# A change to a kernel

A Trainium2 kernel in raw Bass. Each change is traced through the code before it is run; then its result is given, and at the end why.

## The inputs

From the reference program:

~~~python
D_MODEL = 1024
BATCH = 1
SEQ = 1024
DEPTH = 1
N_ATTN_HEADS = 8
HEAD_DIM = 64
ATTN_WIDTH = N_ATTN_HEADS * HEAD_DIM
CONV_GROUPS = 8
CONV_WIDTH = 512
CONV_K = 3
D_FF = 4 * D_MODEL
PLE_DIM = 256
Q_BLOCK = 128
EPS = 1e-6
SPLIT_SIZES = (ATTN_WIDTH, ATTN_WIDTH, ATTN_WIDTH, CONV_WIDTH, CONV_WIDTH, CONV_WIDTH, D_MODEL, D_MODEL)
SPLIT_POINTS = tuple(int(v) for v in np.cumsum(SPLIT_SIZES)[:-1])
D_IN = sum(SPLIT_SIZES)
DEPTH_2 = 2
N_MEM = 256
BLOCK_Q = 128
MIX_WIDTH = D_MODEL
MEM_WIDTH = D_MODEL // 4
MAIN_WIDTH = MIX_WIDTH - MEM_WIDTH
MEM_HEADS = 4
MEM_DIM = MEM_WIDTH // MEM_HEADS
MLA_V = 64
MLA_HEADS = MAIN_WIDTH // MLA_V
MLA_NOPE = 64
MLA_ROPE = 32
MLA_QK = MLA_NOPE + MLA_ROPE
Q_LORA = 384
KV_LORA = 256
ROPE_THETA = 10000.0
MAX_POS_OFFSET = 4096
FOX_DIM = 64
FOX_HEADS = MAIN_WIDTH // FOX_DIM
N_A = (DEPTH_2 + 1) // 2
N_B = DEPTH_2 // 2
A_IN = Q_LORA + KV_LORA + MLA_ROPE + MEM_WIDTH + MIX_WIDTH
_drawn_inputs = setup_inputs
def setup_inputs(seed=0):
    out = dict(first_inputs(seed))
    for name, value in second_inputs(seed + 1).items():
        if name != "x":
            out[name + "_2"] = value
    return out
def setup_inputs(seed=0):
    import zlib
    import numpy as np
    out = dict(_drawn_inputs(seed))
    spreads = {}
    factors = {'g_ple': 8.0,
     'norm_pre_2': 5.145,
     'norm_post_2': 7.744,
     'mem_norm_2': 8.0,
     'q_norm_a_2': 8.0,
     'kv_norm_a_2': 8.0}
    for name, (base, spread) in spreads.items():
        noise = np.random.default_rng([zlib.crc32(name.encode()), seed]).standard_normal(out[name].shape)
        drawn = base * np.exp(spread * noise) if base else spread * noise
        out[name] = __import__('jax').numpy.asarray(drawn.astype(out[name].dtype))
    for name, factor in factors.items():
        out[name] = (out[name] * factor).astype(out[name].dtype)
    return out
~~~

## The kernel

This version passes the check below. Parts that the changes do not touch are left out, as marked.

~~~python
from contextlib import ExitStack
import numpy as np
import concourse.bass as bass
from concourse import mybir
F32 = mybir.dt.float32
F32R = mybir.dt.float32r
I32 = mybir.dt.int32
ALU = mybir.AluOpType
ACT = mybir.ActivationFunctionType
AX = mybir.AxisListType
P = 128
S = 1024
D = 1024
KT = D // P
HALF = 512
N_MEM = 256
# ... lines 17 to 19 left out
FF = 4 * D
FF_CHUNK = 256
# ... lines 22 to 29 left out
C_ID, C_ONE, C_TRI, C_REST = 0, 128, 256, 384
# ... lines 31 to 35 left out
V_PRE, V_POST, V_MLP, V_POSTMLP, V_PLE = 0, 8, 16, 24, 32
# ... lines 37 to 47 left out
class Tally:
    def __init__(self):
        self.counts = {}
    def now(self, what):
        return self.counts.get(what if isinstance(what, str) else id(what), 0)
    def take(self, what, k=1):
        before = self.now(what)
        self.counts[what if isinstance(what, str) else id(what)] = before + k
        return before
    def next(self, what, k=1):
        return self.take(what, k) + k
def program(nc, wall, vecs, consts, xt, pt, memt, pos, spill_x, spill_o, spill_out, spill_gate, out):
    ctx = ExitStack()
    def sb(name, shape, dt):
        return ctx.enter_context(nc.sbuf_tensor(name, shape, dt))
    def sem(name):
        return ctx.enter_context(nc.semaphore(name))
# ... lines 65 to 70 left out
    zero_r = sb("zero_r", [P, P], F32R)
# ... lines 72 to 75 left out
    with nc.sbuf_tensor("xold_t", [P, KT, S], F32) as xold_t, nc.sbuf_tensor("z_t", [P, KT, S], F32) as z_t:
# ... lines 77 to 84 left out
    rt, rs = (small[:, 0:8], small[:, 32:40]), small[:, 8:16]
    nm, rsum, rinv = (small[:, a:a + 4] for a in (20, 24, 28))
    region = nc.sbuf_base
    def at(unit, name, shape, dt, extra=0):
        with ExitStack() as s:
            if unit or extra:
                s.enter_context(nc.sbuf_tensor(name + "_below", [P, unit * UNIT // 4 + extra // 4], F32))
            t = s.enter_context(nc.sbuf_tensor(name, shape, dt))
        return t
    assert region + UNITS * UNIT <= nc.sbuf_usable_end, (region, nc.sbuf_usable_end)
    gate_t = z_t
    ident, ones = con[:, C_ID:C_ID + P], con[:, C_ONE:C_ONE + P]
# ... lines 97 to 103 stand in the diff
    vs = [(at(u, f"v_h{u}", [P, 8, P], F32R), at(u + 1, f"v_l{u}", [P, 8, P], F32R)) for u in (6, 16)]
    vts = [at(u, f"vt{u}", [P, S], F32) for u in (6, 16)]
    op = at(0, "op", [P, 2, S], F32R)
    op_h, op_l = op[:, 0, :], op[:, 1, :]
    zb = [at(18 + i, f"zb{i}", [P, 2, HALF], F32) for i in range(3)]
    pw_l = [at(18 + i, f"pw_l{i}", [P, 2, HALF], F32R) for i in range(3)]
    eb = [at(21 + i, f"eb{i}", [P, 2, HALF], F32) for i in range(3)]
    sp_l = [at(21 + i, f"sp_l{i}", [P, 2, HALF], F32R) for i in range(3)]
    sp_h = [at(24 + i, f"sp_h{i}", [P, 2, HALF], F32R) for i in range(2)]
    pw_h = at(26, "pw_h", [P, 2, HALF], F32R)
# ... lines 114 to 125 left out
    p_t = at(16, "p_t", [P, 2, S], F32)
    p_h, p_l = at(18, "p_h", [P, 2, S], F32R), at(20, "p_l", [P, 2, S], F32R)
    pg = at(22, "pg", [P, S], F32)
# ... lines 129 to 134 stand in the diff
    vm_l = [at(19 + 2 * i, f"vm_l{i}", [P, 2, 2 * P], F32R, 2048) for i in range(2)]
    prob = [[at(16, "prob00", [P, S], F32), at(17, "prob01", [P, S], F32)],
            [at(22, "prob10", [P, S], F32), at(23, "prob11", [P, S], F32)]]
    pt_h = [at(24 + i, f"pt_h{i}", [P, HALF], F32R) for i in range(2)]
    pt_l = [at(24 + i, f"pt_l{i}", [P, HALF], F32R, 2048) for i in range(2)]
# ... lines 140 to 144 left out
    ka_h, ka_l = at(5, "ka_h", [P, S], F32R), at(6, "ka_l", [P, S], F32R)
    kvf = at(7, "kvf", [P, S], F32)
    va_h, va_l = at(15, "va_h", [P, 8, 64], F32R), at(15, "va_l", [P, 8, 64], F32R, 2048)
# ... lines 148 to 154 stand in the diff
    fvt = at(0, "fvt", [P, S], F32)
    a_base, a_head, b_all = at(1, "a_base", [P, S], F32), at(2, "a_head", [P, S], F32R), at(3, "b_all", [P, S], F32R)
# ... lines 157 to 161 left out
    aux = ctx.enter_context(nc.psum_tensor("aux", [P, 2, HALF], F32))
    row = aux[:, :, :].rearrange("p a b -> p (a b)")
    ob = ctx.enter_context(nc.psum_tensor("ob", [P, 2, HALF], F32))
    init_in, p_in, m_in, pos_in, xold_in = map(sem, ("init_in", "p_in", "m_in", "pos_in", "xold_in"))
    x_in = [sem(f"x_in{k}") for k in range(KT)]
    raw_in, out_in = [sem(f"raw_in{i}") for i in range(2)], [sem(f"out_in{i}") for i in range(4)]
    ot_out, spill_done, end_out = map(sem, ("ot_out", "spill_done", "end_out"))
    w_high, w_split, slab_begun, work_done = map(sem, ("w_high", "w_split", "slab_begun", "work_done"))
    work_free = [sem(f"work_free{i}") for i in range(2)]
# ... lines 171 to 177 stand in the diff
    tri_done, d_ready, pwh_ready, pwl_ready = map(sem, ("tri_done", "d_ready", "pwh_ready", "pwl_ready"))
    av_done, oh_ready, o_ready = map(sem, ("av_done", "oh_ready", "o_ready"))
    abs_ready, ea_ready, pw_ready, rest_done = map(sem, ("abs_ready", "ea_ready", "pw_ready", "rest_done"))
    z_done, z_free, piece_done, piece_free = map(sem, ("z_done", "z_free", "piece_done", "piece_free"))
    op_left, o_in = map(sem, ("op_left", "o_in"))
    nm_ready, pn_ready, pt_done = map(sem, ("nm_ready", "pn_ready", "pt_done"))
    pth_ready, ptl_ready, oa_done, oa_taken = map(sem, ("pth_ready", "ptl_ready", "oa_done", "oa_taken"))
    table_ready, sin_ready, qn_ready, rope_ready = map(sem, ("table_ready", "sin_ready", "qn_ready", "rope_ready"))
    row_done = sem("row_done")
    ahead_ready, fox_ready = map(sem, ("ahead_ready", "fox_ready"))
    gate_out, gate_in = [sem(f"gate_out{i}") for i in range(2)], sem("gate_in")
    silu_ready = sem("silu_ready")
    block = ctx.enter_context(nc.Block())
    def barrier(eng, t, me):
        eng.drain().then_inc(me, 1)
        n = t.next("end")
        eng.wait_ge(act_end, n)
        eng.wait_ge(dve_end, n)
    SB_UNITS = []
    for pair in range(SB_PAIRS):
        for chunk in range(2):
            for kb in range(4 * chunk + 3, -1, -1):
                first = min(max(kb * P - chunk * HALF, 0), HALF - 256)
                SB_UNITS.append((pair, chunk, kb, first, HALF - first))
# ... lines 202 to 234 left out
    def _(sp):
        sp.dma_start(con[:], consts).then_inc(init_in, 16)
        sp.dma_start(vec[:], vecs).then_inc(init_in, 16)
        for k in range(KT):
            sp.dma_start(x_t[:, k, :], xt[k * P:(k + 1) * P, :]).then_inc(x_in[k], 16)
# ... lines 240 to 248 left out
        for k in range(KT):
            sp.wait_ge(final_ready, k + 1)
            sp.dma_start(out[k * P:(k + 1) * P, :], x_t[:, k, :]).then_inc(end_out, 16)
        sp.wait_ge(end_out, 16 * KT)
    @block.gpsimd
    def _(pool):
        def split(s, slab_words):
# ... lines 256 to 259 left out
            pool.tensor_tensor(wh[:, s, :, :], raw[:, s, :, :], ones.unsqueeze(1).broadcast_to([P, KT, P]), ALU.mult).then_inc(w_high, 1)
# ... lines 261 to 271 left out
    def _(pe):
# ... lines 273 to 285 left out
        def proj(w, sl, ks, rh, rl, n=S, ready=None):
            halves = [(a, min(a + HALF, n)) for a in range(0, n, HALF)]
# ... lines 288 to 298 left out
        def product(ks, rh, rl, n=S, ready=None, sl=None):
            sl = slab() if sl is None else sl
# ... lines 301 to 303 left out
        def transposes(src, n):
            w, slot = work()
            for j in range(n):
# ... lines 307 to 337 stand in the diff
        pe.wait_ge(init_in, 32)
        pe.wait_ge(const_ready, 1)
        norm_stats(KT, S)
        ready = norm_tiles(KT)
        def sb_project(piece, pair):
            if piece == "vt":
                evacuated(t.now("work") - 1)
# ... lines 345 to 347 left out
        def sb_part(step):
# ... lines 349 to 356 left out
            for k in range(a, b):
                if piece == "vt":
                    m = pe.transpose(ps[:, PIECE_SLOT, k * P:(k + 1) * P], vts[pair % 2][:, k * P:(k + 1) * P], ident)
# ... lines 360 to 369 left out
        def logits(u):
            pair, chunk, kb, first, n = SB_UNITS[u]
# ... lines 372 to 382 left out
        def suffix(u, tri):
            first, n = SB_UNITS[u][3:]
# ... lines 385 to 393 left out
        def av(u):
            pair, chunk, kb, first, n = SB_UNITS[u]
            pe.wait_ge(pwl_ready, u + 1)
            if first_of_chunk(u):
                if t.now("chunks") > 0:
                    pe.wait_ge(o_ready, t.now("chunks"))
# ... lines 400 to 443 left out
        t.take(tile_split, CONV_TILES)
        def from_split(ktiles):
            base = t.take(tile_split, ktiles)
            return lambda i: pe.wait_ge(tile_split, base + i + 1)
        ready = from_split(KT)
        with_sums(lambda m: product(range(KT), hh, hl, ready=ready if m == 0 else None))
        norm_row(S)
        split_ready = norm_tiles(KT)
        def ready(k):
            square_sums(k, KT, S)
            split_ready(k)
        nch = FF // FF_CHUNK
        for c in range(nch + 1):
            if c < nch:
# ... lines 458 to 460 left out
                if c == 0:
                    norm_row(S)
            if c > 0:
                b = t.take(tile_split, 2)
                for q in range(2):
                    sl = slab()
# ... lines 467 to 477 stand in the diff
        for q in range(2):
            sl = slab()
            for m in range(4):
                product([2 * m, 2 * m + 1], p_h, p_l, sl=sl, ready=ready)
                ready = None
# ... lines 483 to 493 stand in the diff
        for layer in range(2):
            for j in range(2):
                product(range(KT), m_h, m_l, n=N_MEM, ready=ready)
                ready = None
                if not row_made:
                    norm_row(S)
                    row_made = True
            for j in range(2):
                w = product(range(KT), m_h, m_l, n=N_MEM)
                evacuated(w)
                transposes(mv, 2)
        ready = norm_tiles(KT)
        def attend(heads, pieces, project, q_of, k_of, v_of, rows, keys_of, causal, bias=None):
            def scores(n, qi):
# ... lines 508 to 514 left out
                if bias:
                    if qi == 0:
                        pe.wait_ge(ahead_ready, t.next(ahead_ready))
                    parts.append((bias[0][:, q0:q0 + P], bias[1], P))
                for a, b in widths(keys):
# ... lines 520 to 523 left out
                    if masked:
                        m = pe.matmul(ps[:, slot, b - 256:b], id_r[:, :], neg_r[:, qi, :], start=False, stop=True,
                                      skip_group_check=True)
                m.then_inc(work_done, 1)
            def turn(n, j):
                if j == 0:
                    pe.wait_ge(pn_ready, t.next(pn_ready, 2))
# ... lines 531 to 556 left out
            for now, before, piece, following in attention_steps(heads, pieces):
# ... lines 558 to 562 left out
                for i in range(2):
                    if now is not None:
                        scores(now, i)
# ... lines 566 to 573 left out
        def memory_attention(layer, ready):
            product(range(KT), hh, hl, ready=ready)
            product(range(KT), hh, hl)
            attend(4, MEMORY[layer], lambda piece, group: product(range(KT), hh, hl),
                   lambda h: [q[:, h % 2, :] for q in pads[h // 2]], lambda h: (km_h[layer][:, h // 2, :], km_l[layer][:, h // 2, :]),
                   lambda h, kb: (vm_h[layer][:, kb, h * 64:h * 64 + 64], vm_l[layer][:, kb, h * 64:h * 64 + 64]),
                   P, lambda c: N_MEM, False)
# ... lines 581 to 583 left out
        def output():
            ready = from_split(KT)
            with_sums(lambda m: product(range(KT), y_h, y_l, ready=ready if m == 0 else None))
# ... lines 587 to 596 stand in the diff
        product(range(KT), hh, hl)
        norm_row(S)
        readykv = norm_tiles(2)
        product(range(KT), hh, hl)
        state = {}
        def latent_piece(piece, h):
# ... lines 603 to 605 left out
            elif piece == "kv":
# ... lines 607 to 612 left out
        evacuated(t.now("work") - 1)
# ... lines 614 to 616 left out
        norm_stats(KT, S)
        ready = norm_tiles(KT)
# ... lines 619 to 638 left out
    def _(act):
        t = Tally()
        def work():
            w = t.take("work")
            act.wait_ge(work_done, w + 1)
            return w, w % 2
        def skip(n=1):
            t.take("work", n)
        def evacuated(w):
            act.wait_ge(work_free[w % 2], w // 2 + 1)
        def chain(ins):
            ins.then_inc(act_chain, 1)
            act.wait_ge(act_chain, t.next(act_chain))
        def copy(out_, in_, scale=1.0):
            return act.activation(out_, in_, ACT.Copy, scale=scale)
        def take_out(dst, func=ACT.Copy, n=S, **kw):
            w, slot = work()
            act.activation(dst, ps[:, slot, 0:n], func, **kw).then_inc(work_free[slot], 1)
            return w
        def square(src, n=S):
            i = t.take(sq_used)
# ... lines 660 to 667 stand in the diff
                if ready:
                    ready(k)
                square(src[:, k, :], n)
            roots(n, d)
        def take_out_with_square(dst):
            w, slot = work()
            square(ps[:, slot, :])
            copy(dst, ps[:, slot, :]).then_inc(work_free[slot], 1)
        def norm_tiles(ktiles, n, dst, between=None):
            for k in range(ktiles):
                act.wait_ge(nt_ready, t.next(nt_ready))
                copy(dst[:, k, :], nt[k % 2][:, 0:n]).then_inc(nh_ready, 1)
                if between:
                    between(k)
        def updated():
            base = t.take(upd_ready, KT)
            return lambda i: act.wait_ge(upd_ready, base + i + 1)
# ... lines 685 to 689 left out
        norm_stats(x_t, KT, S, D, lambda k: act.wait_ge(x_in[k], 16))
# ... lines 691 to 706 left out
        for step in range(NU + 4):
# ... lines 708 to 738 left out
            if 0 <= done < NU and SB_UNITS[done][2] == 0:
# ... lines 740 to 745 left out
                copy(op_h[HI, cols], ob[0:64, 1, :]).then_inc(oh_ready, 1)
# ... lines 747 to 771 left out
        act.wait_ge(work_done, t.now("work"))
        act.wait_ge(tile_ready, base + KT)
        act.dma_start(x_t[:, :, :], xt.rearrange("(k p) s -> p k s", p=P)).then_inc(xold_in, 16)
# ... lines 775 to 780 left out
        for k in range(KT):
            updated_tile(k)
            square(x_t[:, k, :])
            act.activation(hh[:, k, :], x_t[:, k, :], ACT.Identity, scale=vcol(V_MLP + k)).then_inc(nh_ready, 1)
        roots(S, D)
        nch = FF // FF_CHUNK
        for c in range(nch + 1):
            if c < nch:
                for j in range(2):
                    w = t.take("work")
                    evacuated(w)
                    chain(act.activation(ff[:, :], fr[:, :], ACT.Square))
                    copy(f_h[c % 2][:, j, :], ff[:, :]).then_inc(high_ready, 1)
            if c == 1:
                for m in range(KT):
                    take_out(y_t[:, m, :])
            elif 1 < c < nch:
                skip(KT)
            elif c == nch:
                for m in range(KT):
                    w = t.take("work")
                    evacuated(w)
                    square(y_t[:, m, :])
        act.dma_start(p_t[:, :, :], pt.rearrange("(k p) s -> p k s", p=P)).then_inc(p_in, 16)
        roots(S, D)
        act.wait_ge(p_in, 16)
        for k in range(2):
            copy(p_h[:, k, :], p_t[:, k, :]).then_inc(high_ready, 1)
        norm_stats(x_t, KT, S, D, updated())
# ... lines 810 to 830 stand in the diff
        norm_tiles(KT, N_MEM, m_h)
        def memory_out(i):
            layer, j = i // 4, i % 2
            if i % 4 < 2:
                w, slot = work()
                copy(km_h[layer][:, j, :], ps[:, slot, 0:N_MEM]).then_inc(high_ready, 1)
            else:
                take_out(mv[:, :], n=N_MEM)
                w, slot = work()
                copy(vm_h[layer][:, :, j * P:(j + 1) * P], ps[:, slot, 0:N_MEM].rearrange("p (k f) -> p k f", k=2)).then_inc(high_ready, 1)
        norm_tiles(KT, S, hh, memory_out)
        def attend(heads, pieces, project, keys_of, tile_of):
            def turned():
                g = t.take("pt")
                act.wait_ge(pt_done, g + 1)
                copy(pt_h[g % 2][:, :], aux[:, g % 2, :]).then_inc(pth_ready, 1)
            for now, before, piece, following in attention_steps(heads, pieces):
                groups = keys_of(before % 4) // 256 if before is not None else 0
                for i in range(2):
                    if i < groups:
                        turned()
                    if now is not None:
                        keys = keys_of(now % 4)
                        w = t.take("work")
                        j = (2 * now + i) % 4
                        act.wait_ge(nm_ready, t.next(nm_ready))
# ... lines 857 to 862 left out
                if before is not None:
# ... lines 864 to 867 left out
                    if c == 0 and h % 2 == 0:
                        if t.now(ot_out) > 0:
                            act.wait_ge(ot_out, t.now(ot_out))
                    copy(ot[rows, c * 256:(c + 1) * 256], ob[0:64, o % 2, 0:256]).then_inc(oa_taken, 1)
                    if c == 3 and h % 2 == 1:
                        act.wait_ge(oa_taken, t.now("oa"))
                        act.dma_start(spill_out[tile_of(h // 2)], ot[:, :]).then_inc(ot_out, 16)
# ... lines 875 to 893 left out
        def gates_from_dram():
            for i in range(2):
                act.wait_ge(gate_out[i], 8 * t.now("gates"))
            act.dma_start(gate_t[:, :, :], spill_gate.rearrange("k p s -> p k s")).then_inc(gate_in, 16)
        def gates_and_output(gates_here):
            barrier(act, t, act_end)
            act.wait_ge(ot_out, t.now(ot_out))
# ... lines 901 to 905 left out
            def residual():
                act.wait_ge(spill_done, spilled[0])
                act.dma_start(xold_t[:, :, :], spill_x).then_inc(xold_in, 16)
# ... lines 909 to 949 left out
        act.activation(trig[HI, :], ang[1][HI, :], ACT.Sin).then_inc(sin_ready, 1)
# ... lines 951 to 962 left out
        def latent_piece(piece, h):
            if piece == "q":
                w, slot = work()
                copy(qf[LO, :], ps[LO, slot, :], SCALE_MLA).then_inc(qn_ready, 1)
                act.wait_ge(rope_ready, t.next(rope_ready))
# ... lines 968 to 979 left out
        ready = updated()
# ... lines 981 to 1010 left out
    def _(dve):
        t = Tally()
        def work():
            w = t.take("work")
            dve.wait_ge(work_done, w + 1)
            return w, w % 2
        def skip(n=1):
            t.take("work", n)
        def evacuated(w):
            dve.wait_ge(work_free[w % 2], w // 2 + 1)
        def link(ins):
            ins.then_inc(dve_chain, 1)
            return t.next(dve_chain)
        def chain(ins):
            dve.wait_ge(dve_chain, link(ins))
        def low(dst, src, hi):
            return dve.tensor_tensor(dst, src, hi.bitcast(F32), ALU.subtract)
        def low_out(dst, hi, slot_src, slot):
            dve.wait_ge(high_ready, t.next(high_ready))
# ... lines 1030 to 1040 stand in the diff
                if k < ktiles:
                    if k >= 2:
                        dve.wait_ge(norm_ready, base + k - 1)
                    dve.scalar_tensor_tensor(out=nt[k % 2][:, 0:n], in0=src[:, k, :], scalar=vcol(gain + k),
                                                 in1=row[:, 0:n], op0=ALU.mult, op1=ALU.mult).then_inc(nt_ready, 1)
                if k > 0:
                    dve.wait_ge(nh_ready, t.next(nh_ready))
                    low(lo[:, k - 1, :], nt[(k - 1) % 2][:, 0:n], hi[:, k - 1, :]).then_inc(norm_ready, 1)
                    if between:
                        between(k - 1)
# ... lines 1051 to 1057 stand in the diff
                if k < KT:
                    now = link(dve.scalar_tensor_tensor(out=ysrc[:, k, :], in0=ysrc[:, k, :], scalar=vcol(gain + k),
                                                        in1=row[:, :], op0=ALU.mult, op1=ALU.mult))
                if k > 0:
                    dve.wait_ge(dve_chain, before)
# ... lines 1063 to 1068 stand in the diff
                dve.memset(q[HI, 0, :].bitcast(F32), 0.0)
                i = dve.memset(q[LO, 1, :].bitcast(F32), 0.0)
            return i
        def q_pair(q_high, q_low):
            w, slot = work()
            dve.wait_ge(high_ready, t.next(high_ready))
            for h, rows in ((0, LO), (1, HI)):
                i = dve.scalar_tensor_tensor(out=q_low[rows, h, :], in0=ps[rows, slot, :], scalar=SCALE_64,
                                             in1=q_high[rows, h, :].bitcast(F32), op0=ALU.mult, op1=ALU.subtract)
            i.then_inc(work_free[slot], 1)
        dve.wait_ge(init_in, 32)
        for dst, c in ((tri_r, C_TRI), (rest_r, C_REST), (id_r, C_ID)):
            dve.tensor_copy(dst[:, :], con[:, c:c + P])
# ... lines 1082 to 1087 stand in the diff
                return
            dve.wait_ge(high_ready, t.next(high_ready))
            if piece == "q":
                q_high, q_low = pads[pair % 2]
                for h, rows in ((0, LO), (1, HI)):
                    i = dve.scalar_tensor_tensor(out=q_low[rows, h, :], in0=ps[rows, slot, :], scalar=SCALE_64,
                                                 in1=q_high[rows, h, :].bitcast(F32), op0=ALU.mult, op1=ALU.subtract)
                i.then_inc(free, 1)
            elif piece == "k":
# ... lines 1097 to 1103 left out
        for step in range(NU + 4):
            a, m, b = step, step - 1, step - 2
            if 0 <= b < NU:
                pair, chunk, kb, first, n = SB_UNITS[b]
                z = zb[b % 3]
                dve.wait_ge(tri_done, b + 1)
                d = dve.tensor_tensor(z[:, :, 0:n], z[:, :, 0:n], aux[:, :, first:first + n], ALU.subtract)
# ... lines 1111 to 1116 left out
            if 0 <= m < NU:
                pair, chunk, kb, first, n = SB_UNITS[m]
# ... lines 1119 to 1145 left out
            if 0 <= done < NU and SB_UNITS[done][2] == 0:
                chunk = SB_UNITS[done][1]
                dve.wait_ge(oh_ready, t.next(oh_ready))
                cols = slice(chunk * HALF, (chunk + 1) * HALF)
                low(op_l[LO, cols], ob[0:64, 0, :], op_h[LO, cols])
                low(op_l[HI, cols], ob[0:64, 1, :], op_h[HI, cols]).then_inc(o_ready, 1)
# ... lines 1152 to 1156 left out
        for j in range(CONV_TILES):
# ... lines 1158 to 1160 left out
            dve.tensor_tensor(cu[:, 2:2 + S], ps[:, slot, :], cc[:, :], ALU.mult).then_inc(work_free[slot], 1)
# ... lines 1162 to 1164 left out
            chain(dve.tensor_scalar(cv[:, :], cu[:, 2:2 + S], vcol(V_CONV + 8 + j), None, ALU.mult))
            for tap in (1, 0):
                chain(dve.scalar_tensor_tensor(out=cv[:, :], in0=cu[:, tap:tap + S], scalar=vcol(V_CONV + 4 * tap + j),
                                               in1=cv[:, :], op0=ALU.mult, op1=ALU.add))
            w, slot = work()
            dve.tensor_tensor(cv[:, :], cv[:, :], ps[:, slot, :], ALU.mult).then_inc(work_free[slot], 1)
            dve.wait_ge(high_ready, t.next(high_ready))
            low(c_l[:, j, :], cv[:, :], c_h[:, j, :]).then_inc(tile_split, 1)
        for m in range(KT):
            wa, wc = t.take("work"), t.take("work")
            w, slot = work()
            evacuated(wa)
            dve.tensor_tensor(ga[:, :], ps[:, slot, :], ga[:, :], ALU.mult).then_inc(work_free[slot], 1)
            w2, slot = work()
            evacuated(wc)
            dve.tensor_tensor(gc[:, :], ps[:, slot, :], gc[:, :], ALU.mult).then_inc(work_free[slot], 1)
            evacuated(w)
            evacuated(w2)
            dve.tensor_tensor(mix_t[:, m, :], ga[:, :], gc[:, :], ALU.add).then_inc(tile_ready, 1)
        for k in range(KT):
# ... lines 1185 to 1196 stand in the diff
        chain(dve.tensor_copy(row_sb[:, :], row[:, :]))
        nch = FF // FF_CHUNK
        t.take(tile_split, CONV_TILES + KT)
        for c in range(nch + 1):
            if c < nch:
                for j in range(2):
                    w, slot = work()
                    dve.scalar_tensor_tensor(out=fr[:, :], in0=ps[:, slot, :], scalar=0.0, in1=row_sb[:, :],
                                             op0=ALU.max, op1=ALU.mult).then_inc(work_free[slot], 1)
                    dve.wait_ge(high_ready, t.next(high_ready))
                    low(f_l[c % 2][:, j, :], ff[:, :], f_h[c % 2][:, j, :]).then_inc(tile_split, 1)
                    t.take(tile_split)
# ... lines 1209 to 1228 stand in the diff
            layer, j = i // 4, i % 2
            if i % 4 < 2:
                w, slot = work()
                low_out(km_l[layer][:, j, :], km_h[layer][:, j, :], ps[:, slot, 0:N_MEM], slot)
            else:
                skip()
                w, slot = work()
                low_out(vm_l[layer][:, :, j * P:(j + 1) * P], vm_h[layer][:, :, j * P:(j + 1) * P],
                        ps[:, slot, 0:N_MEM].rearrange("p (k f) -> p k f", k=2), slot)
        norm_row(S, 1)
        norm_tiles(x_t, KT, S, V_PRE2, hh, hl, memory_out)
        def attend(heads, pieces, project, keys_of, forget=False):
            def maximum(n, qi):
                w, slot = work()
                i = (2 * n + qi) % 4
                dve.tensor_reduce(nm[:, i:i + 1], ps[:, slot, 0:keys_of(n % 4)], AX.X, ALU.max, negate=True).then_inc(nm_ready, 1)
                return w
            def normed(n, qi, w):
                i = (2 * n + qi) % 4
                evacuated(w)
                chain(dve.reciprocal(rinv[:, i:i + 1], rsum[:, i:i + 1]))
                p = prob[n % 2][qi][:, 0:keys_of(n % 4)]
                dve.tensor_scalar(p, p, rinv[:, i:i + 1], None, ALU.mult).then_inc(pn_ready, 1)
            def turned():
                g = t.take("pt")
                dve.wait_ge(pth_ready, t.next(pth_ready))
                low(pt_l[g % 2][:, :], aux[:, g % 2, :], pt_h[g % 2][:, :]).then_inc(ptl_ready, 1)
            def forget_terms(n):
                h, c = divmod(n, 4)
                dve.tensor_scalar(a_head[:, c * 256:(c + 1) * 256], a_base[:, c * 256:(c + 1) * 256], ccol(C_HEAD + h),
                                  None, ALU.mult).then_inc(ahead_ready, 1)
            if forget:
                forget_terms(0)
            for now, before, piece, following in attention_steps(heads, pieces):
# ... lines 1263 to 1271 left out
                for i in range(2):
                    if now is not None:
                        normed(now, i, ws[i])
# ... lines 1275 to 1280 left out
        def memory_attention(layer):
            q_pair(*pads[0])
            q_pair(*pads[1])
            attend(4, MEMORY[layer], lambda piece, group: skip(), lambda c: N_MEM)
        def gates_and_output(gain, ready, gates_here):
            barrier(dve, t, dve_end)
            n_out = t.take("out_use", KT) // 4
            for m in range(KT):
                if gates_here:
                    w = t.take("work")
# ... lines 1291 to 1295 left out
                dve.wait_ge(out_in[m % 4], 16 * (n_out + m // 4 + 1))
                dve.tensor_tensor(g, g, go[m % 4][:, :], ALU.mult).then_inc(tile_ready, 1)
# ... lines 1298 to 1305 stand in the diff
            return dve.tensor_tensor(dst[64:96, :], ps[64:96, slot, :], dst[64:96, :], ALU.add)
        barrier(dve, t, dve_end)
# ... lines 1308 to 1313 stand in the diff
        chain(dve.tensor_scalar(a1, a0, ccol(C_INV, HI), None, ALU.mult))
        chain(dve.tensor_scalar(a2, a1, 1.0 / (2 * np.pi), None, ALU.mult))
        chain(dve.tensor_scalar(a2, a2, ccol(C_OFF, HI), None, ALU.add))
        chain(dve.tensor_scalar(a2, a2, 12582912.0, None, ALU.add))
        chain(dve.tensor_scalar(a2, a2, -12582912.0, None, ALU.add))
# ... lines 1319 to 1322 left out
        for c in (c1, c2, c3):
            chain(dve.scalar_tensor_tensor(out=a1, in0=a2, scalar=-c, in1=a1, op0=ALU.mult, op1=ALU.add))
        chain(dve.tensor_scalar(a1, a1, ccol(C_SHIFT, HI), None, ALU.add))
# ... lines 1326 to 1329 left out
        dve.wait_ge(sin_ready, t.next(sin_ready))
        chain(dve.tensor_scalar(trig[96:P, :], trig[96:P, :], ccol(C_SIGN, slice(96, P)), None, ALU.mult))
# ... lines 1332 to 1336 left out
        dve.tensor_scalar(trig[HI, :], trig[HI, :], SCALE_MLA, None, ALU.mult)
        barrier(dve, t, dve_end)
        dve.wait_ge(high_ready, t.next(high_ready))
# ... lines 1340 to 1343 left out
        def latent_piece(piece, h):
            if piece == "q":
                w, slot = work()
                dve.wait_ge(qn_ready, t.next(qn_ready))
                dve.tensor_tensor(qf[HI, :], ps[HI, slot, :], trig[HI, :], ALU.mult).then_inc(rope_ready, 1)
                dve.wait_ge(high_ready, t.next(high_ready))
# ... lines 1350 to 1370 left out
        chain(dve.scalar_tensor_tensor(out=fe[:, :], in0=fx[:, :], scalar=0.0, in1=fe[:, :], op0=ALU.min, op1=ALU.subtract))
        chain(dve.tensor_tensor_scan(out=fx[:, :], data0=fone[:, :], data1=fe[:, :], initial=0.0, op0=ALU.mult, op1=ALU.add))
# ... lines 1373 to 1400 left out
    for at, a, b in cols:
# ... lines 1402 to 1446 left out
    for at, g in gains:
# ... lines 1448 to 1456 left out
    before = i[:, None] < i[None, :]
# ... lines 1458 to 1504 left out
~~~

## The check

Each version is built for the chip and then run in the instruction-level simulator with its race detector on. The run must end, and the outputs must be finite and agree with the reference within bounds. A version can fail by a data race, a semaphore race, a deadlock, NaN or inf, wrong values, a read of memory that it has not written, or a refusal by the build. The simulator fills memory that was never written with NaN and refuses most reads of bytes that still belong to an earlier tile.

## Change 1, to the kernel above

~~~diff
--- before.py
+++ after.py
@@ -97,7 +97,7 @@
     x_t = at(0, "x_t", [P, KT, S], F32)
     y_t = at(8, "y_t", [P, KT, S], F32)
     sq = [at(24 + i, f"sq{i}", [P, S], F32) for i in range(2)]
-    diag = at(26, "diag", [P, S], F32)
+    acc = at(26, "acc", [P, S], F32)
     nt = [at(22 + i, f"nt{i}", [P, S], F32) for i in range(2)]
     pads = [(at(8 + 4 * i, f"qp_h{i}", [P, 2, S], F32R), at(10 + 4 * i, f"qp_l{i}", [P, 2, S], F32R)) for i in range(2)]
     ks = [(at(2 + 2 * i, f"k_h{i}", [P, S], F32R), at(3 + 2 * i, f"k_l{i}", [P, S], F32R)) for i in range(2)]
@@ -129,6 +129,7 @@
     m_t = at(16, "m_t", [P, KT, N_MEM], F32)
     m_h, m_l = at(10, "m_h", [P, KT, N_MEM], F32R), at(12, "m_l", [P, KT, N_MEM], F32R)
     mv = at(14, "mv", [P, N_MEM], F32)
+    m_sq, m_acc = at(18, "m_sq", [P, KT, N_MEM], F32), at(20, "m_acc", [P, N_MEM], F32)
     km_h = [at(18 + 2 * i, f"km_h{i}", [P, 2, N_MEM], F32R) for i in range(2)]
     km_l = [at(18 + 2 * i, f"km_l{i}", [P, 2, N_MEM], F32R, 2048) for i in range(2)]
     vm_h = [at(19 + 2 * i, f"vm_h{i}", [P, 2, 2 * P], F32R) for i in range(2)]
@@ -148,7 +149,7 @@
     qa, ka, va = ((qa_h, qa_l), (qa2_h, qa2_l)), ((ka_h, ka_l), (ka2_h, ka2_l)), ((va_h, va_l), (va2_h, va2_l))
     trig = at(18, "trig", [P, S], F32)
     qf = at(19, "qf", [P, S], F32)
-    ang = [at(26, "ang0", [P, S], F32), at(19, "ang1", [P, S], F32), at(18, "ang2", [P, S], F32)]
+    ang = [at(22, "ang0", [P, S], F32), at(19, "ang1", [P, S], F32), at(18, "ang2", [P, S], F32)]
     posi = at(15, "posi", [P, S], I32)
     kf = [(at(4 + 2 * i, f"kf_h{i}", [P, S], F32R), at(5 + 2 * i, f"kf_l{i}", [P, S], F32R)) for i in range(2)]
     vf = [(at(18 + 2 * i, f"vf_h{i}", [P, 8, P], F32R), at(19 + 2 * i, f"vf_l{i}", [P, 8, P], F32R)) for i in range(2)]
@@ -171,7 +172,8 @@
     act_end, dve_end, act_chain, dve_chain = map(sem, ("act_end", "dve_end", "act_chain", "dve_chain"))
     const_ready = sem("const_ready")
     high_ready, tile_ready, tile_split = map(sem, ("high_ready", "tile_ready", "tile_split"))
-    sq_ready, sq_used, rt_ready, diag_ready = map(sem, ("sq_ready", "sq_used", "rt_ready", "diag_ready"))
+    sq_ready, sq_used, rt_ready, rs_ready = map(sem, ("sq_ready", "sq_used", "rt_ready", "rs_ready"))
+    msq_ready, macc_ready, mstat_done = map(sem, ("msq_ready", "macc_ready", "mstat_done"))
     nt_ready, nh_ready, norm_ready = map(sem, ("nt_ready", "nh_ready", "norm_ready"))
     upd_ready, final_ready = map(sem, ("upd_ready", "final_ready"))
     ln_ready, sp_ready, sph_ready, spl_ready = map(sem, ("ln_ready", "sp_ready", "sph_ready", "spl_ready"))
@@ -307,31 +309,40 @@
                 m = pe.transpose(ps[:, slot, j * P:(j + 1) * P], src[:, j * P:(j + 1) * P], ident)
             m.then_inc(work_done, 1)
             return w
+        def clear_sums(bank):
+            pe.matmul(ob[:, bank, 0:8], zero_r[:, :].bitcast(F32), ones[:, 0:8], start=True, stop=True, skip_group_check=True)
+        def column_sums(src, n, bank):
+            for j in range(n // P):
+                m = pe.matmul(ob[:, bank, j:j + 1], src[:, j * P:(j + 1) * P], ones[:, 0:1],
+                              start=False, stop=True, skip_group_check=True)
+            return m
         def square_sums(k, ktiles, n, bank=0):
             pe.wait_ge(sq_ready, t.next(sq_ready))
             if k == 0:
-                pe.matmul(ob[:, bank, 0:8], zero_r[:, :].bitcast(F32), ones[:, 0:8], start=True, stop=True, skip_group_check=True)
-            at_slot = t.take("sq") % 2
+                clear_sums(bank)
+            column_sums(sq[t.take("sq") % 2], n, bank).then_inc(sq_used, 1)
+        def tile_sums(ktiles, n, bank=0):
+            first = t.take("sq", ktiles)
+            t.take(sq_ready, ktiles)
+            clear_sums(bank)
+            if ktiles > 2:
+                pe.wait_ge(sq_used, first + ktiles - 1)
+                column_sums(acc, n, bank)
+            for i in range(first + max(ktiles - 1, 0) if ktiles > 2 else first, first + ktiles):
+                pe.wait_ge(sq_ready, i + 1)
+                column_sums(sq[i % 2], n, bank).then_inc(sq_used, 1)
+        def norm_row(n):
+            pe.wait_ge(rs_ready, t.next(rs_ready))
             for j in range(n // P):
-                m = pe.matmul(ob[:, bank, j:j + 1], sq[at_slot][:, j * P:(j + 1) * P], ones[:, 0:1],
-                              start=False, stop=True, skip_group_check=True)
-            m.then_inc(sq_used, 1)
-        def norm_row(n):
-            pe.wait_ge(diag_ready, t.next(diag_ready))
-            for a in range(0, n, HALF):
-                b = min(a + HALF, n)
-                m = pe.matmul(row[:, a:b], ones, diag[:, a:b], start=True, stop=True)
+                m = pe.transpose(row[:, j * P:(j + 1) * P], rs[:, j:j + 1].broadcast_to([P, P]), ident)
             m.then_inc(row_done, 1)
         def norm_stats(ktiles, n):
-            for k in range(ktiles):
-                square_sums(k, ktiles, n)
+            tile_sums(ktiles, n)
             norm_row(n)
         def with_sums(make):
             for m in range(KT):
                 make(m)
-                if m > 0:
-                    square_sums(m - 1, KT, S)
-            square_sums(KT - 1, KT, S)
+            tile_sums(KT, S)
         def norm_tiles(ktiles):
             base = t.take(norm_ready, ktiles)
             return lambda i: pe.wait_ge(norm_ready, base + i + 1)
@@ -467,11 +478,7 @@
                     for m in range(4):
                         product([2 * m, 2 * m + 1], f_h[(c - 1) % 2], f_l[(c - 1) % 2], sl=sl,
                                 ready=(lambda i: pe.wait_ge(tile_split, b + i + 1)) if q == m == 0 else None)
-                        if c == nch and 4 * q + m >= 2:
-                            square_sums(4 * q + m - 2, KT, S)
-        for m in range(KT - 2, KT):
-            square_sums(m, KT, S)
-        norm_row(S)
+        norm_stats(KT, S)
         norm_stats(KT, S)
         nready = norm_tiles(KT)
         ready = from_split(2)
@@ -483,11 +490,10 @@
         for m in range(KT):
             product(range(KT), hh, hl, ready=nready)
             nready = None
-            if m > 0:
-                square_sums(m - 1, KT, N_MEM, 0)
-                square_sums(m - 1, KT, S, 1)
-        square_sums(KT - 1, KT, N_MEM, 0)
-        square_sums(KT - 1, KT, S, 1)
+        pe.wait_ge(macc_ready, 1)
+        clear_sums(0)
+        column_sums(m_acc, N_MEM, 0).then_inc(mstat_done, 1)
+        tile_sums(KT, S, 1)
         norm_row(N_MEM)
         ready = norm_tiles(KT)
         row_made = False
@@ -587,10 +593,8 @@
             norm_row(S)
         memory_attention(0, ready)
         product(range(KT), hh, hl)
-        for k in range(3):
-            square_sums(k, 3, S, 0)
-        for k in range(2):
-            square_sums(k, 2, S, 1)
+        tile_sums(3, S, 0)
+        tile_sums(2, S, 1)
         product(range(KT), hh, hl)
         norm_row(S)
         readyq = norm_tiles(3)
@@ -660,8 +664,8 @@
             if i >= 2:
                 act.wait_ge(sq_used, i - 1)
             act.activation(sq[i % 2][:, 0:n], src, ACT.Square).then_inc(sq_ready, 1)
-        def roots(n, d, bank=0, after=0):
-            act.wait_ge(sq_used, t.now(sq_used) - after)
+        def roots(n, d, bank=0):
+            act.wait_ge(sq_used, t.now(sq_used))
             act.activation(rt[bank][:, 0:n // P], ob[:, bank, 0:n // P], ACT.Sqrt, bias=ccol(C_EPS), scale=1.0 / d).then_inc(rt_ready, 1)
         def norm_stats(src, ktiles, n, d, ready=None):
             for k in range(ktiles):
@@ -810,21 +814,21 @@
         norm_tiles(KT, S, hh, lambda k: take_out(y_t[:, k, :]))
         act.dma_start(m_t[:, :, :], memt.rearrange("(k p) s -> p k s", p=P)).then_inc(m_in, 16)
         act.wait_ge(m_in, 16)
+        act.activation(m_sq[:, :, :], m_t[:, :, :], ACT.Square).then_inc(msq_ready, 1)
         base = t.take(tile_ready, KT)
         for m in range(KT):
             if m > 0:
-                square(m_t[:, m - 1, :], N_MEM)
                 act.wait_ge(tile_ready, base + m)
                 square(x_t[:, m - 1, :])
             take_out(pg[:, :], ACT.Sigmoid)
         act.wait_ge(tile_ready, base + KT)
-        square(m_t[:, KT - 1, :], N_MEM)
         square(x_t[:, KT - 1, :])
         spilled = [0]
         def spill():
             act.dma_start(spill_x, x_t[:, :, :]).then_inc(spill_done, 16)
             spilled[0] += 16
         spill()
+        act.wait_ge(mstat_done, 1)
         roots(N_MEM, D)
         roots(S, D, 1)
         barrier(act, t, act_end)
@@ -1030,11 +1034,25 @@
             low(dst, slot_src, hi).then_inc(work_free[slot], 1)
         def norm_row(n, bank=0):
             dve.wait_ge(rt_ready, t.next(rt_ready))
-            chain(dve.reciprocal(rs[:, 0:n // P], rt[bank][:, 0:n // P]))
-            for j in range(n // P):
-                i = dve.tensor_scalar(diag[:, j * P:(j + 1) * P], ident, rs[:, j:j + 1], None, ALU.mult)
-            i.then_inc(diag_ready, 1)
+            dve.reciprocal(rs[:, 0:n // P], rt[bank][:, 0:n // P]).then_inc(rs_ready, 1)
             dve.wait_ge(row_done, t.next(row_done))
+        def square_adder(ktiles):
+            first = t.take("sq", ktiles)
+            def add(k):
+                if k == 1:
+                    if first > 0:
+                        dve.wait_ge(sq_used, first)
+                    dve.wait_ge(sq_ready, first + 2)
+                    dve.tensor_tensor(acc[:, :], sq[first % 2][:, :], sq[(first + 1) % 2][:, :], ALU.add).then_inc(sq_used, 2)
+                elif 1 < k < ktiles - 1:
+                    dve.wait_ge(sq_ready, first + k + 1)
+                    dve.wait_ge(sq_used, first + k)
+                    dve.tensor_tensor(acc[:, :], acc[:, :], sq[(first + k) % 2][:, :], ALU.add).then_inc(sq_used, 1)
+            return add
+        def add_squares(ktiles):
+            add = square_adder(ktiles)
+            for k in range(1, ktiles - 1):
+                add(k)
         def norm_tiles(src, ktiles, n, gain, hi, lo, between=None):
             base = t.take(norm_ready, ktiles)
             for k in range(ktiles + 1):
@@ -1051,7 +1069,7 @@
         def norm(src, ktiles, n, gain, hi, lo, bank=0):
             norm_row(n, bank)
             norm_tiles(src, ktiles, n, gain, hi, lo)
-        def update(ysrc, xsrc, dst, gain, ready=upd_ready, low_part=None):
+        def update(ysrc, xsrc, dst, gain, ready=upd_ready, low_part=None, squares=None):
             norm_row(S)
             before = None
             for k in range(KT + 1):
@@ -1063,6 +1081,8 @@
                     dve.tensor_tensor(dst[:, k - 1, :], xsrc[:, k - 1, :], ysrc[:, k - 1, :], ALU.add).then_inc(ready, 1)
                     if low_part and k > 1:
                         low_part(k - 2)
+                    if squares and k > 1:
+                        squares(k - 2)
                 before = now
         def zero_pads(pads):
             for q in pads:
@@ -1082,6 +1102,7 @@
         dve.tensor_copy(neg_flat, con[:, C_NEG:C_NEG + 512])
         dve.memset(zero_r[:, :].bitcast(F32), 0.0)
         zero_pads(pads[0] + pads[1]).then_inc(const_ready, 1)
+        add_squares(KT)
         norm(x_t, KT, S, V_PRE, hh, hl)
         def sb_take(piece, pair, slot, free):
             if piece == "v":
@@ -1185,12 +1206,14 @@
             dve.wait_ge(high_ready, t.next(high_ready))
             low(hl[:, k, :], mix_t[:, k, :], hh[:, k, :]).then_inc(tile_split, 1)
         skip(KT)
+        add_squares(KT)
         dve.wait_ge(xold_in, 16)
         def low_part(k):
             dve.wait_ge(nh_ready, t.next(nh_ready))
             dve.scalar_tensor_tensor(out=hl[:, k, :], in0=x_t[:, k, :], scalar=vcol(V_MLP + k),
                                      in1=hh[:, k, :].bitcast(F32), op0=ALU.mult, op1=ALU.subtract).then_inc(norm_ready, 1)
         t.take(norm_ready, KT)
+        t.take("sq", KT)
         update(y_t, x_t, x_t, V_POST, low_part=low_part)
         low_part(KT - 1)
         norm_row(S)
@@ -1209,20 +1232,31 @@
             if c == 1:
                 skip(KT)
             elif c > 1:
+                if c == nch:
+                    squares = square_adder(KT)
                 for m in range(KT):
                     w, slot = work()
                     dve.tensor_tensor(y_t[:, m, :], y_t[:, m, :], ps[:, slot, :], ALU.add).then_inc(work_free[slot], 1)
-        update(y_t, x_t, x_t, V_POSTMLP)
+                    if c == nch and m > 1:
+                        squares(m - 1)
+        squares = square_adder(KT)
+        update(y_t, x_t, x_t, V_POSTMLP, squares=squares)
+        squares(KT - 2)
         for k in range(2):
             dve.wait_ge(high_ready, t.next(high_ready))
             low(p_l[:, k, :], p_t[:, k, :], p_h[:, k, :]).then_inc(tile_split, 1)
         norm(x_t, KT, S, V_PLE, hh, hl)
         skip(KT)
+        dve.wait_ge(msq_ready, 1)
+        dve.tensor_reduce(m_acc[:, :], m_sq[:, :, :].rearrange("p k s -> p s k"), AX.X, ALU.add).then_inc(macc_ready, 1)
+        squares = square_adder(KT)
         for m in range(KT):
             w = t.take("work")
             evacuated(w)
             chain(dve.tensor_tensor(pg[:, :], pg[:, :], y_t[:, m, :], ALU.mult))
             dve.tensor_tensor(x_t[:, m, :], x_t[:, m, :], pg[:, :], ALU.add).then_inc(tile_ready, 1)
+            if m > 1:
+                squares(m - 1)
         barrier(dve, t, dve_end)
         norm(m_t, KT, N_MEM, V_MEM, m_h, m_l)
         def memory_out(i):
@@ -1298,8 +1332,12 @@
                 dve.wait_ge(high_ready, t.next(high_ready))
                 low(y_l[:, m, :], g, y_h[:, m, :]).then_inc(tile_split, 1)
             skip(KT)
+            add_squares(KT)
             dve.wait_ge(xold_in, 32 if gain == V_POST2 else 48)
-            update(z_t, xold_t, x_t, gain, ready)
+            squares = square_adder(KT) if ready is upd_ready else None
+            update(z_t, xold_t, x_t, gain, ready, squares=squares)
+            if squares:
+                squares(KT - 2)
         def rope(slot, dst):
             chain(dve.tensor_tensor(dst[64:96, :], ps[64:96, slot, :], trig[64:96, :], ALU.mult))
             chain(dve.tensor_tensor(ps[64:96, slot, :], ps[96:P, slot, :], trig[96:P, :], ALU.mult))
@@ -1308,6 +1346,8 @@
         zero_pads(pads[0] + pads[1])
         memory_attention(0)
         barrier(dve, t, dve_end)
+        add_squares(3)
+        t.take("sq", 2)
         dve.wait_ge(pos_in, 16)
         a0, a1, a2 = (a[HI, :] for a in ang)
         chain(dve.tensor_copy(a0, posi[HI, :]))
~~~

### Trace

1. Hunks in order.
 - `diag` at unit 26 becomes `acc`.
 - New `m_sq` (units 18-19) and `m_acc` (unit 20).
 - `ang0` moves from unit 26 to unit 22.
 - Semaphore `diag_ready` becomes `rs_ready`; new `msq_ready`, `macc_ready`, `mstat_done`.
 - PE: `clear_sums`, `column_sums`, `tile_sums` on the `ob` banks; `norm_row` becomes transposes of broadcast `rs` into `row`.
 - PE call sites at the mixer output, the end of the FF, the PLE/memory part and the 3-tile and 2-tile latents use `tile_sums`.
 - ACT: `roots` loses `after`; one `Square` over all of `m_t`; a wait on `mstat_done`.
 - DVE: `norm_row` is one reciprocal; new `square_adder` and `add_squares` on `acc`, `sq`, `sq_ready`, `sq_used`.
 - DVE: `update` takes `squares`; adders are placed in the prologue, after the mixer, in the last FF trip, around `update`, in the PLE loop, in `gates_and_output`, and before the position work.

2. Is the new row correct? Before, `ones` times a diagonal gave `row[p, f] = rs[f]`. Now `pe.transpose(row[:, j*P:(j+1)*P], rs[:, j:j+1].broadcast_to([P, P]), ident)` has input `[p, c] = rs[p, j]`. Its transpose holds `rs[f, j]` in column f of every partition. The values agree. The operands are SBUF fp32 and the output is PSUM. `rs` is written by the reciprocal with `.then_inc(rs_ready, 1)`, and PE waits on it. DVE waits on `row_done` before it can write `rs` again. Closed.

3. The adder protocol for 8 tiles, first = 0. ACT square i waits for `sq_used >= i - 1`.
 - k=1: DVE waits for `sq_ready >= 2`, writes `acc = sq0 + sq1`, adds 2, so `sq_used` = 2.
 - k=2: waits for `sq_ready >= 3` and `sq_used >= 2`, then 3. This wait also completes the previous write of `acc`.
 - k=6: waits for 7 and 6, then `sq_used` = 7.
 - PE: `pe.wait_ge(sq_used, first + ktiles - 1)` is 7; it sums `acc`; the last loop has i = 7 only, waits for `sq_ready >= 8`, and its increment gives 8.
 `add_squares(8)` calls `range(1, 7)`, so k = 1 to 6, each once. ACT square 7 needs 6, which DVE supplies. The next group's k=1 waits for `sq_used >= first` before it writes `acc`, and PE's increment comes after its `acc` matmuls, which complete in program order. Closed for one call per k.

4. Is the increment of 2 allowed? The main page of the Trainium skill says that compute semaphores increment by 1, which reads as a convention beside the 16 of a DMA. No printed line shows a refusal. The step stays open as a small risk.

5. Group 2 (first = 8). PE makes eight products and then runs `tile_sums`. ACT squares each from PSUM and frees the slot. DVE runs `add_squares(KT)` after its `hl` loop and does not wait on PE there except `sq_used >= 8`, which group 1 met. ACT square 10 needs `sq_used >= 9`, and DVE gives 10. No cycle. Group 3 keeps `square_sums` on PE, with `t.take("sq", KT)` on DVE, so the next base is 24 on both sides.

6. Group 4, trip `c == nch`, first = 24. `if c == nch and m > 1: squares(m - 1)` gives m=2 → k=1 and m=7 → k=6. At m=2 it needs `sq_ready >= 26`, the squares of y tiles 0 and 1, whose `work_free` increments DVE has already issued. At m=7 it needs 31, tiles 0 to 6. It closes with six distinct k. Whether another FF buffer shares unit 26 stands in lines left out.

7. Group 5, first = 32, is the one inside `update(y_t, x_t, x_t, V_POSTMLP, squares=squares)`. The loop is `for k in range(KT + 1)`, k = 0 to 8, with `if squares and k > 1: squares(k - 2)`.
 - k=2: `squares(0)`, nothing.
 - k=3: `squares(1)`, `sq_used` 32 → 34.
 - k=5: `squares(3)`, → 36.
 - k=7: `squares(5)`, → 38.
 - k=8: `squares(6)`, which passes `1 < 6 < 7`, → 39.
 After the call comes `squares(KT - 2)`. With KT = 8 that is `squares(6)` once more. Is the last trip really executed? `low_part` answers it: `low_part(k - 2)` runs 0 to 6 in the same loop and only `low_part(KT - 1)` = 7 follows, matching the eight increments of `norm_ready`. So the loop does reach 6, and the trailing call repeats it.

8. What the repeat does. Its waits are `sq_ready >= 39` and `sq_used >= 38`, both already met. It executes `acc += sq[38 % 2]` again and increments `sq_used` a further time.
 - PE waits only for `sq_used >= 39`, which the first `squares(6)` supplies, and then reads `acc` in eight matmuls. The repeated DVE write of `acc` has no wait on PE and PE has none on it. That is an unordered read and write of the same SBUF bytes, met on every schedule.
 - The total becomes 41 instead of 40. ACT's `roots` wait for 40 can be met by DVE's extra increment and PE's increment in either order, so `Sqrt` may read `ob` bank 0 before PE has finished.
 - If the second add wins, tile 6 is counted twice in the norm.
 - In group 6, ACT square 40 waits for `sq_used >= 39` and writes `sq[0]`, which the repeated add reads; by then ACT has waited for `nt_ready`, which DVE raises after the repeat, so this pair is ordered.

9. `gates_and_output` has the same pair, `update(..., squares=squares)` and `squares(KT - 2)`, when `ready is upd_ready`; that is a later instance of the same fault.

10. Memory part. `m_sq` covers `p_h` and `m_acc` covers part of `p_l`. PE read these in the PLE products, and ACT took all eight out in `norm_tiles(..., lambda k: take_out(y_t[:, k, :]))` before writing `m_sq`. DVE writes `m_acc` after `msq_ready`. PE waits on `macc_ready`, ACT on `mstat_done`. Within [P, KT, N_MEM] the rearrange "p s k" reduces over the eight tiles. Closed. `km_h` at unit 18 is written only after the barrier.

11. The 3-tile group: DVE k=1 only, +2; PE waits first+2, reads `acc`, then tile 2. The 2-tile group is summed directly by PE, and DVE skips 2. Those counts agree by themselves.

12. Weighing. Groups 1 to 4 trace clean on the printed lines. The first certain fault is the doubled `squares(6)` after the MLP update. Its earliest consequence is the DVE write of `acc` against PE's read released by `sq_used` = 39. The two increments of `sq_used` that compete for the wait at 40 come after that, and wrong norms would come last. The forecast is a data race, with a semaphore race as the nearest alternative.

Verdict before the run: it fails with a data race (chance of passing: 3 in 100).

### Result

The version failed with a data race.

~~~text
RaceCondition: Single-core race (core 0)
READ(acc) without proper synchronization with prior op WRITE(acc) which is DVE instruction #675, but this READ is only synchronized with DVE instructions through #673.
Prior Instruction I-22160 : DVE TensorTensor wait:S[sq_used]>=38 out=[dt.float32@acc_set:[[1024, 128], [1, 1024]]] in=[dt.float32@acc_set:[[1024, 128], [1, 1024]], dt.float32@sq0_set:[[1024, 128], [1, 1024]]] op=AluOpType.add  update:S[sq_used]++1
Current Instruction I-22163 : DVE TensorTensor wait:S[sq_used]>=38 out=[dt.float32@acc_set:[[1024, 128], [1, 1024]]] in=[dt.float32@acc_set:[[1024, 128], [1, 1024]], dt.float32@sq0_set:[[1024, 128], [1, 1024]]] op=AluOpType.add  update:S[sq_used]++1
~~~

## Trying a fix

Step 7 found the repeated `squares(6)`: both printed instructions wait for `sq_used` 38 and read `sq0`. The message pairs the second add with the first add's write of `acc`, DVE #675, rather than with PE as step 8 expected. Step 9's copy goes too.

~~~diff
--- before.py
+++ after.py
@@ -1242,5 +1242,4 @@
         squares = square_adder(KT)
         update(y_t, x_t, x_t, V_POSTMLP, squares=squares)
-        squares(KT - 2)
         for k in range(2):
             dve.wait_ge(high_ready, t.next(high_ready))
@@ -1337,6 +1336,4 @@
             squares = square_adder(KT) if ready is upd_ready else None
             update(z_t, xold_t, x_t, gain, ready, squares=squares)
-            if squares:
-                squares(KT - 2)
         def rope(slot, dst):
             chain(dve.tensor_tensor(dst[64:96, :], ps[64:96, slot, :], trig[64:96, :], ALU.mult))
~~~

Each `update` that is given `squares` now adds k = 1 to 6 once: DVE brings `sq_used` to `first + 7`, PE's last increment to `first + 8`, and every later write of `acc` waits for the one before. No space changes. The risk is a later fault that the first hid: the memory sums, the `ang0` move to unit 22, or `add_squares(3)` after the barrier, whose ACT side stands in lines left out. The printed counts close, so a pass is likely. Chance of passing: 82 in 100.

The patched version failed with a data race.

~~~text
RaceCondition: Single-core race (core 0)
WRITE(acc) without proper synchronization with prior op READ(ot) that updates ot_out to 32, but this WRITE only waited on ot_out >= 16. The prior op is SDMA packets on HWDGE queue of Activation (qActDynamicHW) engines 0,1,2,3,4,5,6,7,8,9,10,11,12,13,14,15 (#16 on engine 0).
Prior Instruction I-19005 : ACT DMACopy wait:S[oa_taken]>=16 out=[dt.float32@spill_out_set+917504:[[1024, 128], [1, 1024]]] in=[dt.float32@ot_set:[[1024, 128], [1, 1024]]] queue=qActDynamicHW mode=Copy oob_is_err=True cce_op=AluOpType.bypass single_packet=False ant_dge_precooked=True  update:S[ot_out]+=16
Current Instruction I-22591 : DVE TensorTensor out=[dt.float32@acc_set:[[1024, 128], [1, 1024]]] in=[dt.float32@sq0_set:[[1024, 128], [1, 1024]], dt.float32@sq1_set:[[1024, 128], [1, 1024]]] op=AluOpType.add  update:S[sq_used]+=2
~~~

### A second try, on top of the first

The first fault is gone; another that it hid now shows. `acc`, at unit 26, shares bytes with `ot`, whose placement line is left out but whose overlap the message states. In `memory_attention(0)`, four heads send `ot` out twice, so `ot_out` reaches 16 and then 32. ACT waits for 16 before it refills `ot`; the second DMA, to tile 7 of `spill_out`, may still read after DVE's barrier. The current instruction adds `sq0` and `sq1` with `sq_used` += 2: k = 1 of `add_squares(3)`, which the change put before `pos_in`. DVE needs `ot_out` >= 32 there. Moving `acc` would need a unit free in every phase. The printed `gates_and_output` of ACT waits for `ot_out` after its barrier, likely ahead of the squares behind `add_squares(KT)`.

~~~diff
--- before.py
+++ after.py
@@ -1344,4 +1344,5 @@
         memory_attention(0)
         barrier(dve, t, dve_end)
+        dve.wait_ge(ot_out, 32)
         add_squares(3)
         t.take("sq", 2)
~~~

The wait covers both completions of 16, so the write of `acc` follows every read of `ot`. ACT issues both DMAs before it reaches its barrier, so no cycle forms. The third DMA's increment is ordered after the counted 32, because ACT waits for `ot_out` before it refills `ot`, so it cannot race. The risk that remains is another tile at unit 26 or 22 in the left-out lines of the later attention and gate phases. Chance of passing: 80 in 100.

The patched version passed the check.

The run confirms that both races are gone; the patched version was not run on a chip. The patch cures the second fault. "follows every read of `ot`" is too wide: the wait covers the first two DMAs. "a unit free in every phase" is too: free while `acc` is live suffices. That ACT issues both DMAs before its barrier, and that its squares in `gates_and_output` come after its wait for `ot_out`, are guesses at left-out lines. No run tested the `gates_and_output` hunk alone.

## Why change 1 failed

The rule that decides the first fault comes from the message: a read on the same engine, here DVE, needs a wait or an explicit drain that covers the write before it. With one call per k, each wait for `first + k` covers the previous write of `acc`. Before the change `update` kept no accumulator.

The second fault follows another rule: a DMA may read its source until its completion count arrives, and a barrier of ACT and DVE does not cover a DMA whose completion follows from no wait that either engine has passed. Before the change, `diag` was written only after `rt_ready`, and `ang0` only after `pos_in`; the ACT lines that would order these after the DMA are left out.

A chip could be harmed (not run). The VectorE page of the Trainium skill says that DRAIN does not make a same-engine read-after-write safe, though its measured cases have other shapes. Beyond that, by the code, the repeat adds tile 6 a second time, races with PE's read of `acc`, and leaves `sq_used` one too high. In the second fault the add could overwrite bytes that the DMA has not yet read.

The trace in hindsight. The forecast was right. Step 7 decided it, by showing that `update` already reaches `squares(6)`; its counts 34, 36, 38 and 39 recount correctly.

Step 12 is false in "Its earliest consequence is the DVE write of `acc` against PE's read": the checker met DVE's own read of `acc` first. Step 8 noted that `sq_used >= 38` was "already met" without concluding that the repeat's own read of `acc` is not ordered after the first add. The PE race and the surplus increment in step 8 follow from the code but were not reported.

Step 9's second instance is real by the code, and the patched version lacks it. Step 4's doubt about an increment of 2 closes for the checker, since the patched version keeps it; the chip stays open. Step 6 asked whether another buffer shares unit 26, but only for the FF. Step 11 checked only the counts of the 3-tile group; the second run shows that `ot` lies on the bytes of `acc` and that this group's first write needed an ordering after the DMA that reads `ot`, which the trace never considered.

To carry over. When a per-tile callback is added to a lagged loop and a call is placed after it, list the indices that the loop itself reaches. A repeated index reuses an old semaphore threshold, which no longer covers the previous write of the accumulator. When a buffer gets an earlier first write, look also for DMAs that may still read its bytes.
